# A change to a kernel

A Trainium2 kernel in raw Bass. Each change is traced through the code before it is run; then its result is given, and at the end why.

## The inputs

From the reference program:

~~~python
D_MODEL = 1024
BATCH = 1
SEQ = 256
DEPTH = 2
N_MIXERS = 2
N_LRU_LAYERS = (DEPTH + 1) // 2
N_POOL_LAYERS = DEPTH // 2
D_FF = 11 * D_MODEL // 4
D_RNN = 5 * D_MODEL // 4
LRU_HEADS = 16
LRU_HEAD_DIM = D_RNN // LRU_HEADS
CONV_WIDTH = 4
LRU_C = 8.0
POOL_WINDOWS = (2, 4, 8, 16)
POOL_GROUPS = len(POOL_WINDOWS)
POOL_GROUP_DIM = D_MODEL // POOL_GROUPS
PLE_DIM = 256
RMS_EPS = 1e-6
DA_HEADS = 4
DA_QK_DIM = 64
DA_V_DIM = 2 * DA_QK_DIM
DA_QK_WIDTH = DA_HEADS * 2 * DA_QK_DIM
DA_WIDTH = DA_HEADS * DA_V_DIM
ROPE_THETA = 500000.0
ROT_DIM = DA_QK_DIM // 4
Q_BLOCK = 128
HG_HEADS = 4
HG_K_DIM = 128
HG_V_DIM = 128
HG_K_WIDTH = HG_HEADS * HG_K_DIM
HG_V_WIDTH = HG_HEADS * HG_V_DIM
HG_CHUNK = 64
FFN_HIDDEN = -(-8 * D_MODEL // (3 * 256)) * 256
NORM_EPS = 1e-6
IN_SIZES = (DA_QK_WIDTH, DA_QK_WIDTH, DA_WIDTH,
            HG_K_WIDTH, HG_K_WIDTH, HG_K_WIDTH, HG_V_WIDTH, HG_V_WIDTH,
            D_MODEL, D_MODEL)
IN_WIDTH = sum(IN_SIZES)
def setup_inputs(seed=0):
    out = dict(first_inputs(seed))
    for name, value in second_inputs(seed + 1).items():
        if name != "x":
            out[name + "_2"] = value
    return out
def setup_inputs(seed=0):
    import zlib
    import numpy as np
    out = dict(_drawn_inputs(seed))
    spreads = {}
    factors = {'lru_b_a': 24.319,
     'lru_b_x': 8.0,
     'da_norm_2': 4.692,
     'hg_norm_2': 7.232,
     'ffn_norm_2': 2.906,
     'final_norm_2': 8.271}
    for name, (base, spread) in spreads.items():
        noise = np.random.default_rng([zlib.crc32(name.encode()), seed]).standard_normal(out[name].shape)
        drawn = base * np.exp(spread * noise) if base else spread * noise
        out[name] = __import__('jax').numpy.asarray(drawn.astype(out[name].dtype))
    for name, factor in factors.items():
        out[name] = (out[name] * factor).astype(out[name].dtype)
    return out
~~~

## The kernel

This version passes the check below. Parts that the changes do not touch are left out, as marked.

~~~python
from contextlib import ExitStack
import numpy as np
import concourse.bass as bass
from concourse import mybir
F32 = mybir.dt.float32
F32R = mybir.dt.float32r
I32 = mybir.dt.int32
U8 = mybir.dt.uint8
ALU = mybir.AluOpType
ACT = mybir.ActivationFunctionType
AX_X = mybir.AxisListType.X
P = 128
S = 256
T = S // P
D = 1024
KT = D // P
F = 2816
R = 1280
RT = R // P
# ... lines 20 to 23 left out
FC = 256
CH = F // FC
RAW = 3
RING = 3
AHEAD = 2
HEADS = 4
LEVELS = (128, 64, 32, 16, 8, 4, 2, 1)
POOL_WINDOWS = (2, 4, 8, 16)
ROT = 8
TWO_PI = 6.283185307179586
PI_HI, PI_MID = 6.28125, 0.0019350051879882812
PI_LO = TWO_PI - PI_HI - PI_MID
ROUND = 12582912.0
# ... lines 37 to 42 stand in the diff
L_XB = 2560
L_XC = L_XB + RT * (S + 3) + 2
L_GELU = L_XC + RT * S
L_IG = L_GELU + RT * S
BAND = L_IG + RT * S
POOL_M, POOL_B, POOL_S = 4096, 6144, 7168
Z, Q_B, V_B, A_QK, A_V, G_B, GATE_A, GATE_B = 2048, 4096, 5120, 6144, 8192, 9216, 10240, 12288
# ... lines 50 to 58 left out
def head_pieces():
    out = []
    for head in range(8):
        row = 0
        while row < HD:
# ... lines 64 to 66 left out
            row += n
    return out
def build(nc, a, out):
    ctx = ExitStack()
    def sb(name, shape, dt=F32):
        return ctx.enter_context(nc.sbuf_tensor(name, shape, dt))
    def sem(name):
        return ctx.enter_context(nc.semaphore(name))
    with ctx:
        raw = sb("raw", [P, RAW, BW])
# ... lines 77 to 84 stand in the diff
        gain_col = sb("gain_col", [P, 13, KT])
        ident = sb("ident", [P, P])
        level_mask = sb("level_mask", [P, len(LEVELS), P], U8)
        scr = sb("scr", [P, SCRATCH])
        stat = sb("stat", [P, 132])
        rrow = sb("rrow", [P, S])
        conv_w = sb("conv_w", [P, 4, RT])
        lru_c = sb("lru_c", [P, 4, RT])
        cpos = sb("cpos", [P, 6, RT])
        eps = sb("eps", [P, 2])
# ... lines 95 to 99 left out
        psA = ctx.enter_context(nc.psum_tensor("psA", [P, 4, 512], F32))
        psD = ctx.enter_context(nc.psum_tensor("psD", [P, 4, 512], F32))
        def view(at, *shape):
            n = int(np.prod(shape))
            v = scr[:, at:at + n]
            names = "abcd"[:len(shape)]
            if len(shape) == 1:
                return v
            return v.rearrange(f"p ({' '.join(names)}) -> p {' '.join(names)}", **dict(zip(names[1:], shape[1:])))
        xn = view(XN, T, D)
        tmp_att = view(PROB, T * 512)
        level_words = view(POOL_M, len(LEVELS), P).bitcast(I32)
# ... lines 112 to 117 stand in the diff
        consts_loaded, gain_loaded = sem("consts_loaded"), sem("gain_loaded")
        band_zeroed, band_loaded = sem("band_zeroed"), sem("band_loaded")
        p_loaded, pool_loaded, mix_loaded = sem("p_loaded"), sem("pool_loaded"), sem("mix_loaded")
        ident_loaded, first_gain_loaded, gains_loaded, gains_turned, gains_ready = sem("ident_loaded"), sem("first_gain_loaded"), sem("gains_loaded"), sem("gains_turned"), sem("gains_ready")
        h_ready, ssq_ready, mean_ready, rms_ready = sem("h_ready"), sem("ssq_ready"), sem("mean_ready"), sem("rms_ready")
        hg_ready, turner_ready = sem("hg_ready"), sem("turner_ready")
# ... lines 124 to 129 stand in the diff
        prod_hi_ready, prod_lo_ready = sem("prod_hi_ready"), sem("prod_lo_ready")
        dve_step, act_step = sem("dve_step"), sem("act_step")
        eps_ready, cpos_exp, cpos_ready = sem("eps_ready"), sem("cpos_exp"), sem("cpos_ready")
        xb_ready, xc_ready, gates_done, gates_ready = sem("xb_ready"), sem("xc_ready"), sem("gates_done"), sem("gates_ready")
        tanh_ready, decay_ready, mult_ready = sem("tanh_ready"), sem("decay_ready"), sem("mult_ready")
        gate_in, rows_biased = sem("gate_in"), sem("rows_biased")
        gelu_ready, y_ready, sig_ready = sem("gelu_ready"), sem("y_ready"), sem("sig_ready")
        angles_ready, rope_ready = sem("angles_ready"), sem("rope_ready")
        proj_evac, forget_evac = sem("proj_evac"), sem("forget_evac")
        gap_ready, soft_ready, kk_ready = sem("gap_ready"), sem("soft_ready"), sem("kk_ready")
        lb_in, lb_out = sem("lb_in"), sem("lb_out")
        decay_in, decay_out = sem("decay_in"), sem("decay_out")
        scaled_ready, pair_done, pair_taken = sem("scaled_ready"), sem("pair_done"), sem("pair_taken")
        rec_done, rec_square, rec_sum, rec_rms, rec_ready = sem("rec_done"), sem("rec_square"), sem("rec_sum"), sem("rec_rms"), sem("rec_ready")
        roped, qk_turned, qkT_ready = sem("roped"), sem("qk_turned"), sem("qkT_ready")
        scores_done, max_ready, exp_ready, w_ready = sem("scores_done"), sem("max_ready"), sem("exp_ready"), sem("w_ready")
        w_turned, wT_ready, att_done, att_rows = sem("w_turned"), sem("wT_ready"), sem("att_done"), sem("att_rows")
        att_square, att_sum, att_rms, att_ready = sem("att_square"), sem("att_sum"), sem("att_rms"), sem("att_ready")
        lam_in, lam_exp = sem("lam_in"), sem("lam_exp")
        merged, rows_done = sem("merged"), sem("rows_done")
        stored = sem("stored")
# ... lines 151 to 185 left out
        NP, NL = len(PROJ), len(LEVELS)
# ... lines 187 to 194 left out
        def _(sp):
# ... lines 196 to 198 left out
            def load(n_at, n, src):
                if isinstance(n_at, int):
                    if n_at >= RAW:
                        sp.wait_ge(lo_ready, n_at - RAW + 1)
                else:
                    sp.wait_ge(lo_ready, n_at - (RAW - 1))
                sp.dma_start(dst(n, src), src).then_inc(raw_landed[n % RAW], 16)
            for stage, nxt in zip(plan, plan[1:] + [("end",)]):
                kind = stage[0]
                if kind == "ffn":
# ... lines 209 to 212 left out
                    with sp.Fori(0, (CH - 3) // 2) as j:
                        for e in range(2):
                            up = wg[:, bass.ds((2 * j + (e + 2)) * FC, FC)], wu[:, bass.ds((2 * j + (e + 2)) * FC, FC)]
# ... lines 216 to 249 left out
        def _(pool):
            band = view(BAND, 2, 2, GT, 384)
            pool.memset(scr[:, BAND:BAND + 2 * 2 * GT * 384], 0.0).then_inc(band_zeroed, 1)
            for i, g in enumerate(gains[1:]):
                pool.dma_start(gain_rows[1][i * KT:(i + 1) * KT, :], g.rearrange("(k p) -> k p", p=P)).then_inc(gains_loaded, 16)
# ... lines 255 to 264 left out
            for m, w in enumerate((a["lru_w_a"][0], a["lru_w_x"][0])):
                for head, row, tile, part, cnt in head_pieces():
                    col = head * HD - (tile - 1) * P
                    for g in range(2):
                        pool.dma_start(band[part:part + cnt, m, g, tile, col:col + HD],
                                       w[8 * g + head, row:row + cnt, :]).then_inc(band_loaded, 16)
# ... lines 271 to 273 left out
            for stage, nxt in zip(plan, plan[1:] + [("end",)]):
# ... lines 275 to 285 left out
                if kind == "pool":
# ... lines 287 to 290 left out
                    for t in range(T):
                        pool.tensor_tensor(xn[:, t, :], h[:, t, :], view(POOL_B, D), ALU.add).then_inc(rows_biased, 1)
# ... lines 293 to 299 left out
                if kind == "lru" or kind == "ple" and stage[2] == 0:
                    i = 0 if kind == "lru" else 1
                    pool.wait_ge(h_ready, 2 * T * (updates + 1))
                    pool.dma_start(view(PTOK, T, S), a["p"][i].rearrange("b (t p) d -> p (b t) d", p=P)).then_inc(p_loaded, 16)
                if kind == "lru" or kind == "mix" and stage[1] == 0:
                    l = 0 if kind == "lru" else 1
                    pool.wait_ge(h_ready, 2 * T * (updates + 1))
                    pool.dma_start(view(NRM_DA, 512), a["da_norm_2"][l].rearrange("(o d) -> o d", o=1).broadcast_to([P, 512])).then_inc(mix_loaded, 16)
                    pool.dma_start(view(NRM_HG, 512), a["hg_norm_2"][l].rearrange("(o d) -> o d", o=1).broadcast_to([P, 512])).then_inc(mix_loaded, 16)
                    pool.dma_start(view(LAM, 256), a["da_lambda_2"][l].rearrange("(o i) d -> o (i d)", o=1).broadcast_to([P, 256])).then_inc(mix_loaded, 16)
# ... lines 310 to 316 stand in the diff
        pool_pieces = [(psA[:, q, :].rearrange("p (k s) -> p k s", k=2), (slice(2 * q, 2 * q + 2), slice(0, S))) for q in range(4)]
        def ple_piece():
            return psA[:, 1, :].rearrange("p (k s) -> p k s", k=2), (slice(8, 10), slice(0, S))
        rec_pieces = [(psD[:, c, :].rearrange("p (k s) -> p k s", k=2), (slice(4 + 2 * c, 6 + 2 * c), slice(0, S))) for c in range(2)]
        att_pieces = [(psA[:, 2 + c, :].rearrange("p (k s) -> p k s", k=2), c) for c in range(2)]
        SSQ, MEAN_A, ROOT, MEAN, INV, STEP, NEG, RSTD, SPARE = 0, 4, 6, 96, 98, 100, 102, 104, 106
        SSQ2, SUM2, ROOT2, V2, INV2, STEP2, RSTD1, FACTOR = 112, 116, 118, 120, 122, 124, 126, 128
# ... lines 324 to 327 left out
        def span(v):
            return v.rearrange("p a b -> p (a b)")
        @block.scalar
        def _(act):
# ... lines 332 to 337 left out
            def split(n_at, n):
                if isinstance(n_at, int):
                    act.wait_ge(raw_landed[n % RAW], 16 * (n // RAW + 1))
                    if n >= RING:
                        act.wait_ge(block_used, n - RING + 1)
                else:
                    act.wait_ge(raw_landed[n % RAW], 32 * n_at + 16 * (n // RAW + 1))
                    act.wait_ge(block_used, 6 * n_at + (n - RING + 1))
                act.activation(hi[:, n % RING, :], raw[:, n % RAW, :], ACT.Copy).then_inc(hi_ready, 1)
            def split_first(c):
                cs = slice(c * BW // 2, (c + 1) * BW // 2)
                act.wait_ge(raw_landed[0], 16)
                act.activation(hi[:, 0, cs], raw[:, 0, cs], ACT.Copy).then_inc((first_hi, hi_ready)[c], 1)
# ... lines 351 to 355 left out
            def split_to(n):
                split_through(n + AHEAD)
# ... lines 358 to 390 left out
            def norm_stats(late=False):
                k = st["norm"]
                st["norm"] = k + 1
                act.activation(col(SPARE), eps[:, 1:2], ACT.Sqrt)
                for t in range(T):
                    for c in range(2):
                        if late:
                            act.wait_ge(h_ready, 2 * T * (st["updates"] - st["renorm"] + 1))
                        else:
                            act.wait_ge(h_ready, 2 * T * st["updates"] + 2 * t + c + 1)
                        act.activation(squares[:, c, :], h[:, t, half_of[c]], ACT.Square, accum_out=col(SSQ + 2 * t + c)).then_inc(ssq_ready, 1)
                        if c == 0:
                            act.wait_ge(ssq_ready, 2 * T * k + 2 * t + 1)
                            act.activation(col(MEAN_A + t), col(SSQ + 2 * t), ACT.Identity, bias=eps[:, 0:1], scale=1.0 / D).then_inc(mean_ready, 1)
                    act.wait_ge(ssq_ready, 2 * T * k + 2 * t + 2)
                    act.wait_ge(mean_ready, T * k + t + 1)
                    act.activation(col(ROOT + t), col(SSQ + 2 * t + 1), ACT.Sqrt, bias=col(MEAN_A + t), scale=1.0 / D).then_inc(rms_ready, 1)
                if late:
                    st["rstd"] += 1
                if late and st["renorm"]:
                    st["renorm"] = 0
                    act.wait_ge(hg_ready, 2 * T)
                    for t, c in BY_ROWS:
                        if (t, c) == (1, 0):
                            act.wait_ge(ssq2_ready, 2)
                        act.activation(squares[:, c, :], xn[:, t, half_of[c]], ACT.Square, accum_out=col(SSQ2 + 2 * t + c)).then_inc(ssq2_ready, 1)
                    act.wait_ge(sum2_ready, 1)
                    act.activation(stat[:, ROOT2:ROOT2 + 2], stat[:, SUM2:SUM2 + 2], ACT.Sqrt, bias=eps[:, 0:1], scale=1.0 / D).then_inc(rms2_ready, 1)
# ... lines 419 to 422 left out
            def constants(part):
                if part == 0:
                    act.wait_ge(cpos_exp, 1)
                    act.activation(cpos[:, 1, :], cpos[:, 0, :], ACT.Exp, scale=-1.0).then_inc(cpos_exp, 1)
                if part == 1:
                    act.wait_ge(angles_ready, 1)
                    act.activation(rope[:, 0, :, :], rope[:, 4, :, :], ACT.Sin).then_inc(rope_ready, 1)
                    act.activation(rope[:, 1, :, :], rope[:, 5, :, :], ACT.Sin).then_inc(rope_ready, 1)
                if part == 2:
                    act.wait_ge(lb_in, 1)
                    act.activation(lbt[:, 4, :, :], lbt[:, 3, :, :], ACT.Exp, scale=-1.0).then_inc(lb_out, 1)
                    act.wait_ge(lb_out, 1)
                    act.activation(lbt[:, 5, :, :], lbt[:, 4, :, :], ACT.Ln, bias=eps[:, 1:2]).then_inc(lb_out, 1)
                    act.activation(lbt[:, 6, :, :], lbt[:, 2, :, :], ACT.Sigmoid, scale=-1.0).then_inc(lb_out, 1)
            for stage, nxt in zip(plan, plan[1:] + [("end",)]):
# ... lines 438 to 443 left out
                if kind == "rescale":
                    norm_stats()
                    st["updates"] += 1
                if kind == "pool":
                    norm_stats()
                    split_through(n + 1)
                    for part in pool_pieces:
                        piece(*part, nth=st["gain"])
                    st["gain"] += 1
                    n += 1
# ... lines 454 to 486 stand in the diff
                    st["ffn"] += 1
                    st["rows"] += 3
                    st["updates"] += 1
                if kind == "lru":
                    half = R // FC
                    gelu = view(L_GELU, RT, S)
                    r, ig, th = view(L_R, RT, S), view(L_IG, RT, S), view(L_XB, RT, S)
                    def recurrent_gates(g):
                        for ft in range(g * GT, (g + 1) * GT):
                            act.wait_ge(gates_done, ft + 1)
                            act.activation(r[:, ft, :], psD[:, ft % 4, 0:S], ACT.Sigmoid, bias=lru_c[:, 1, ft:ft + 1]).then_inc(gates_ready, 1)
                            act.activation(ig[:, ft, :], psD[:, ft % 4, S:2 * S], ACT.Sigmoid, bias=lru_c[:, 2, ft:ft + 1]).then_inc(gates_ready, 1)
# ... lines 499 to 535 left out
                    act.wait_ge(block_used, n)
# ... lines 537 to 545 left out
                if kind == "ple":
# ... lines 547 to 554 left out
                    def gate(t, c, n=n, rows_=st["rows"], rstd=st["rstd"]):
                        act.wait_ge(rstd_ready, rstd)
                        if (t, c) == (1, 1):
                            act.wait_ge(block_used, n)
                        else:
                            act.wait_ge(rows_done, rows_ - 3 + 2 * c + t + 1)
                        act.activation(view(SIG, T, D)[:, t, half_of[c]], psD[:, 2 * t + c, :], ACT.Sigmoid, scale=col(RSTD + t)).then_inc(sig_ready, 1)
                    st["gate"] = gate
                    st["updates"] += 1
                if kind == "mix":
# ... lines 565 to 593 left out
                    def take(i):
                        act.wait_ge(pair_done, (NL + 1) * l + i + 2)
                        act.activation(near if i < 0 else cross, pairs, ACT.Copy).then_inc(pair_taken, 1)
                    def exponentials(u):
# ... lines 598 to 601 left out
                        for e in range(4):
                            ps = psA[:, 2 + e // 2, (e % 2) * S:(e % 2 + 1) * S]
                            act.activation(prob[:, e, :], ps, ACT.Exp, bias=stat[:, 48 + e:49 + e], scale=0.125,
                                           accum_out=stat[:, 56 + e:57 + e]).then_inc(exp_ready, 1)
                    def weights_turned(u):
                        act.wait_ge(w_turned, UNITS * l + u + 1)
                        act.activation(view(W_T, 512), psD[:, 2, :], ACT.Copy).then_inc(wT_ready, 1)
                    def rows_out(u):
                        act.wait_ge(att_done, UNITS * l + u + 1)
                        act.activation(view(ATT, T, 512)[:, u // 2, (u % 2) * S:(u % 2 + 1) * S], psD[:, 3, 0:S], ACT.Copy).then_inc(att_rows, 1)
                    for i, (c, first) in enumerate(PROJ):
# ... lines 613 to 617 left out
                        if i in (10, 11):
                            e = i - 10
                            act.wait_ge(qk_turned, 2 * l + e + 1)
                            act.activation(view(QK_T + 1024 * e, 1024), span(psA[:, 2:4, :]), ACT.Copy).then_inc(qkT_ready, 1)
# ... lines 622 to 642 left out
                        if i >= QUERY:
                            act.wait_ge(rstd_ready, st["rstd"])
                            act.wait_ge(block_used, n)
                            j = c - first
                            ps = psA[:, proj_bank(i), :].rearrange("p (f s) -> p f s", f=2)
# ... lines 648 to 670 left out
                    act.activation(tmp2[:, 0:T * 512], span(psD[:, 0:2, :]), ACT.Square).then_inc(rec_square, 1)
# ... lines 672 to 688 left out
        def _(dve):
# ... lines 690 to 695 left out
            def split(n_at, n):
                dve.wait_ge(hi_ready, n_at if n_at is not None else n + 1)
                dve.tensor_tensor(lo[:, n % RING, :], raw[:, n % RAW, :], hi[:, n % RING, :].bitcast(F32), ALU.subtract).then_inc(lo_ready, 1)
# ... lines 699 to 702 left out
            def split_to(n):
                split_through(n + AHEAD)
# ... lines 705 to 777 left out
            def norm_stats(factor=None, row=True):
                for t in range(T):
                    root(t)
                if st["renorm"]:
                    st["renorm"] = 0
                    two = lambda c: stat[:, c:c + 2]
                    step(dve.tensor_copy(two(RSTD1), two(RSTD)))
                    dve.wait_ge(ssq2_ready, 2 * T)
                    pairs = stat[:, SSQ2:SSQ2 + 2 * T].rearrange("p (t c) -> p t c", c=2)
                    step(dve.tensor_reduce(two(SUM2), pairs, AX_X, ALU.add))
                    settle()
                    step(dve.tensor_tensor(two(SUM2), two(SUM2), two(RSTD), ALU.mult))
                    settle()
                    step(dve.tensor_tensor(two(SUM2), two(SUM2), two(RSTD), ALU.mult))
                    settle()
                    dve.memset(stat[:, 14:15], 0.0).then_inc(sum2_ready, 1)
                    for t, c in BY_ROWS:
                        dve.tensor_scalar(h[:, t, half_of[c]], xn[:, t, half_of[c]], col(RSTD1 + t), None, ALU.mult).then_inc(h_ready, 1)
                    dve.wait_ge(rms2_ready, 1)
                    inverse_root(D, 2, SUM2, ROOT2, V2, INV2, STEP2)
                    step(dve.tensor_tensor(two(RSTD), two(RSTD), two(INV2), ALU.mult))
                    settle()
                if factor is not None:
                    step(dve.tensor_scalar(stat[:, FACTOR:FACTOR + 2], stat[:, RSTD:RSTD + 2], factor, None, ALU.mult))
                    settle()
                dve.memset(stat[:, 15:16], 0.0).then_inc(rstd_ready, 1)
                if row:
                    for t in range(T):
                        diagonal_of(t).then_inc(turner_ready, 1)
            def take_row():
                st["row"] = st.get("row", 0) + 1
                dve.wait_ge(row_done, st["row"])
                dve.tensor_copy(rrow[:], psD[:, 0, 0:S]).then_inc(row_ready, 1)
                dve.wait_ge(row_ready, st["row"])
            def take_gains(i):
                cols = span(gain_col[:, gain_cols[i], :])
                dve.wait_ge(gains_turned, i + 1)
                dve.tensor_copy(cols, psD[:, 3, 0:cols.shape[1]]).then_inc(gains_ready, 1)
                dve.wait_ge(gains_ready, i + 1)
                if i:
                    dve.tensor_tensor(gain_col[:, RENORM, :], gain_col[:, RENORM, :], gain_col[:, len(gains) - 1, :], ALU.mult).then_inc(gains_ready, 1)
                    dve.wait_ge(gains_ready, 3)
            def by_row(ps):
                return ps.rearrange("p (f s) -> p f s", s=S), rrow[:].unsqueeze(1).broadcast_to([P, 2, S])
# ... lines 822 to 839 left out
            def head_sums(squares_, square_ready, nth, sum_ready):
                dve.wait_ge(square_ready, nth)
                dve.tensor_reduce(stat[:, 16:24], squares_.rearrange("p (e v) -> p e v", v=P), AX_X, ALU.add).then_inc(sum_ready, 1)
# ... lines 843 to 855 left out
            def constants(part):
# ... lines 857 to 926 left out
            for stage, nxt in zip(plan, plan[1:] + [("end",)]):
# ... lines 928 to 952 left out
                if kind == "pool":
# ... lines 954 to 965 left out
                    def pooled(t, c, n=n):
                        summed(t, c, n, True)
                        y = view(POOL_M, T, D)[:, t, half_of[c]]
                        step(dve.tensor_tensor(y, psD[:, 2 * t + c, :], view(POOL_S, D)[:, half_of[c]], ALU.mult))
                        settle()
                        dve.wait_ge(rows_biased, t + 2)
                        return dve.tensor_tensor(h[:, t, half_of[c]], xn[:, t, half_of[c]], y, ALU.add)
# ... lines 973 to 1020 stand in the diff
                    def fed_forward(t, c, n=n, columns=by_columns(nxt)):
                        summed(t, c, n, columns)
                        return dve.scalar_tensor_tensor(h[:, t, half_of[c]], psD[:, 2 * t + c, :], col(FACTOR + t), h[:, t, half_of[c]], ALU.mult, ALU.add)
                    st["update"], st["early"] = fed_forward, 3
                    st["ffn"] += 1
                    st["updates"] += 1
                if kind == "lru":
                    half = R // FC
                    xb, xc = view(L_XB, RT, S + 3), view(L_XC, RT, S)
                    r, ig, th = view(L_R, RT, S), view(L_IG, RT, S), view(L_XB, RT, S)
# ... lines 1031 to 1033 left out
                    def evacuate(i):
                        dve.wait_ge(block_used, n + 1)
                        ps, row = by_row(psA[:, i % 4, :])
                        if i < half:
                            dve.tensor_tensor(xb[:, 2 * i:2 * i + 2, 3:S + 3], ps, row, ALU.mult).then_inc(xb_ready, 1)
                        else:
                            i2 = 2 * (i - half)
                            dve.tensor_tensor(gelu[:, i2:i2 + 2, :], ps, row, ALU.mult).then_inc(gate_in, 1)
# ... lines 1042 to 1126 left out
                if kind == "mix":
# ... lines 1128 to 1134 left out
                    def take_forget(i):
                        dve.wait_ge(block_used, n)
                        ds = slice(512 * i, 512 * (i + 1))
                        ps, row = by_row(psA[:, proj_bank(i), :])
                        dve.tensor_tensor(z2[:, ds].rearrange("p (f s) -> p f s", s=S), ps, row, ALU.mult).then_inc(forget_evac, 1)
                        dve.wait_ge(forget_evac, 2 * FORGET * l + 2 * i + 1)
                        dve.scalar_tensor_tensor(tmp2[:, ds], z2[:, ds], -1.0, z2[:, ds], ALU.mult, ALU.max).then_inc(forget_evac, 1)
                    def take_query(i):
                        dve.wait_ge(block_used, n)
                        ps, row = by_row(psA[:, proj_bank(i), :])
                        dve.tensor_tensor(view(Q_B + 512 * (i - FORGET), 2, S), ps, row, ALU.mult).then_inc(query_evac, 1)
# ... lines 1146 to 1168 left out
                    def diagonal():
                        dve.wait_ge(kk_ready, 2 * l + 2)
                        settle()
                        dve.tensor_tensor(view(K_SUM, HS), kk2[:, 0:HS], kk2[:, HS:2 * HS], ALU.add).then_inc(scaled_ready, 1)
# ... lines 1173 to 1203 left out
                    def rotate(e):
# ... lines 1205 to 1216 left out
                        dve.tensor_tensor(x2, w, y, ALU.add).then_inc(roped, 1)
# ... lines 1218 to 1240 left out
                    def attention_weights(u):
# ... lines 1242 to 1251 left out
                        for hh in range(2):
                            dve.scalar_tensor_tensor(w_att[:, hh, :], prob[:, 2 + hh, :], stat[:, 72 + hh:73 + hh], w_att[:, hh, :],
                                                     ALU.mult, ALU.add).then_inc(w_ready, 1)
# ... lines 1255 to 1318 left out
                    dve.scalar_tensor_tensor(rec, view(G_B, T * 512), 1.0, rec, ALU.add, ALU.mult).then_inc(rec_ready, 1)
# ... lines 1320 to 1325 left out
                    dve.wait_ge(block_used, n - 2)
# ... lines 1327 to 1329 left out
                    for t in range(T):
                        for c in range(2):
# ... lines 1332 to 1334 left out
                            dve.tensor_tensor(mrg[:, t, half_of[c]], mrg[:, t, half_of[c]], gb[:, t, half_of[c]], ALU.add).then_inc(merged, 1)
# ... lines 1336 to 1353 left out
        def _(pe):
            st = {"norm": 0, "piece": 0, "ffn": 0, "updates": 0, "row": 0, "turns": None}
            def features(n_at, n, to, fresh=False):
                if n == 0:
                    pe.wait_ge(first_lo, 1)
                else:
                    pe.wait_ge(lo_ready, n_at)
                w_hi = hi[:, n % RING, :].rearrange("p (k f) -> p k f", f=FC)
                w_lo = lo[:, n % RING, :].rearrange("p (k f) -> p k f", f=FC)
                for k0, k1 in [(0, 4), (4, 6), (6, 8)] if fresh else [(0, KT)]:
                    if fresh:
                        xT_pieces(1 if k0 == 6 else 2)
                    if n == 0 and k0 == KT // 2:
                        pe.wait_ge(lo_ready, 1)
                    for f in range(2):
                        if fresh and k0 == 0 and f == 1:
                            st["turns"](3)
                        fs = slice(f * P, (f + 1) * P)
                        for k in range(k0, k1):
                            for e, (w, x) in enumerate(((w_hi, xTh), (w_hi, xTl), (w_lo, xTh))):
# ... lines 1374 to 1379 stand in the diff
                w_hi = hi[:, n % RING, :].rearrange("p (k f) -> p k f", f=FC)
                w_lo = lo[:, n % RING, :].rearrange("p (k f) -> p k f", f=FC)
                for t in range(T):
                    ts = slice(t * P, (t + 1) * P)
                    for k in range(KT):
                        for e, (x, w) in enumerate(((xTh, w_hi), (xTh, w_lo), (xTl, w_hi))):
                            last = pe.matmul(to[:, t * FC:(t + 1) * FC], x[:, k, ts], w[:, k, :], start=(k == 0 and e == 0),
                                             stop=(k == KT - 1 and e == 2))
                last.then_inc(block_used, 1)
            def share(n, x_hi, x_lo, to, t, cs, first, final):
                w_hi = hi[:, n % RING, :].rearrange("p (k f) -> p k f", f=D)
                w_lo = lo[:, n % RING, :].rearrange("p (k f) -> p k f", f=D)
# ... lines 1392 to 1398 left out
            def contract(n_at, n, x_hi, x_lo, to, first=False, final=False):
                pe.wait_ge(lo_ready, n_at)
                for t in range(T):
                    last = share(n, x_hi, x_lo, to, t, (0, 1), first, final)
                last.then_inc(block_used, 1)
            def contract_last(n, x, y, to, first=False, y_ready_at=None, nxt=None):
                pe.wait_ge(lo_ready, n + 1)
                if nxt and by_columns(nxt):
# ... lines 1407 to 1409 left out
                    pe.wait_ge(lo_ready, n + 2)
# ... lines 1411 to 1415 left out
                    share(n, *x, to, 1, (1,), first, False).then_inc(block_used, 1)
                    st["turns"](1)
                    share(n + 1, *y, to, 0, (1,), False, True).then_inc(rows_done, 1)
                    share(n + 1, *y, to, 1, (1,), False, True).then_inc(block_used, 1)
# ... lines 1420 to 1423 left out
                pe.wait_ge(lo_ready, n + 2)
# ... lines 1425 to 1428 left out
                share(n, *x, to, 1, (1,), first, False).then_inc(block_used, 1)
                share(n + 1, *y, to, 1, (1,), False, True).then_inc(block_used, 1)
            def xT_rows(k):
                return xTh[:, k:k + 2], xTl[:, k:k + 2]
            def xT_pieces(k):
                st["piece"] += k
                pe.wait_ge(xT_ready, st["piece"])
            def turn(to, rows_, k, t):
                return pe.transpose(to, rows_[:, t, k * P:(k + 1) * P], ident[:])
            def turns_of(nxt, ready):
                parts = ple_pieces if nxt[0] == "ple" else norm_pieces
                def turns(i):
# ... lines 1441 to 1452 left out
            def turn_gains(i):
# ... lines 1454 to 1458 left out
                pe.transpose(psD[:, 3, 0:rows_in.shape[0]], rows_in, ident[0:rows_in.shape[0], 0:rows_in.shape[0]]).then_inc(gains_turned, 1)
            pe.wait_ge(ident_loaded, 16)
            n = 0
            for stage, nxt in zip(plan, plan[1:] + [("end",)]):
# ... lines 1463 to 1468 left out
                if kind == "pool":
# ... lines 1470 to 1480 left out
                    pe.wait_ge(lo_ready, n + 1)
                    w_hi, w_lo = (v[:, n % RING, :].rearrange("p (k f) -> p k f", f=FC) for v in (hi, lo))
                    st["turns"] = turns_of(nxt, 2 * T * (st["updates"] + 1))
                    for t, c in BY_COLUMNS:
# ... lines 1485 to 1492 left out
                        last.then_inc(block_used if (t, c) == (1, 1) else rows_done, 1)
                        if (t, c) == (0, 1):
                            st["turns"](0)
                    st["turns"](1)
                    st["turns"](2)
                    n += 1
                if kind == "ffn":
                    c0 = st["ffn"] * CH
# ... lines 1501 to 1527 stand in the diff
                                last = turn(psA[:, 1, k * S + t * P:k * S + (t + 1) * P], view(PTOK, T, S), k, t)
                        last.then_inc(turned, 1)
                    x, y = ((prod_hi[:, c % 2], prod_lo[:, c % 2]) for c in (CH - 2, CH - 1))
                    contract_last(n + 2, x, y, psD, y_ready_at=c0 + CH, nxt=nxt)
                    n += 4
                    st["ffn"] += 1
                if kind == "lru":
                    half = R // FC
                    band, xc = view(BAND, 2, 2, GT, 384), view(L_XC, RT, S)
# ... lines 1537 to 1570 left out
                if kind == "ple":
                    xT_pieces(1)
                    pe.wait_ge(lo_ready, n + 1)
                    share(n, *xT_rows(KT), psA, 0, (0, 1), True, True)
                    st["turns"](3)
                    share(n, *xT_rows(KT), psA, 1, (0, 1), True, True).then_inc(block_used, 1)
# ... lines 1577 to 1585 left out
                if kind == "mix":
# ... lines 1587 to 1591 left out
                    def pair(i):
                        k0 = (NL + 1) * l
                        pe.wait_ge(scaled_ready, k0 + i + 2)
                        if i < 0:
                            pe.wait_ge(query_evac, 2 * l + 2)
                        if i >= 0:
                            pe.wait_ge(pair_taken, k0 + i + 1)
                        q, k_ = (q_b, view(K_SUM, HEADS, S)) if i < 0 else (tmp2[:, 0], tmp2[:, 1])
                        ps = psD[:, 0:2, :].rearrange("p b (e s) -> p (b e) s", s=P)
# ... lines 1601 to 1689 left out
                    pe.wait_ge(lo_ready, n + 1)
# ... lines 1691 to 1697 left out
                    share(n, prod_hi[:, 1], prod_lo[:, 1], psA, 1, (0, 1), False, True).then_inc(block_used, 1)
# ... lines 1699 to 1711 left out
                    pe.wait_ge(lo_ready, n + 1)
# ... lines 1713 to 1715 left out
                    share(n, *xT_rows(0), psD, 1, (0, 1), True, False).then_inc(block_used, 1)
# ... lines 1717 to 1758 left out
~~~

## The check

Each version is built for the chip and then run in the instruction-level simulator with its race detector on. The run must end, and the outputs must be finite and agree with the reference within bounds. A version can fail by a data race, a semaphore race, a deadlock, NaN or inf, wrong values, a read of memory that it has not written, or a refusal by the build. The simulator fills memory that was never written with NaN and refuses most reads of bytes that still belong to an earlier tile.

## Change 1, to the kernel above

~~~diff
--- before.py
+++ after.py
@@ -37,6 +37,7 @@
 LAM_INIT = [0.8 - 0.6 * float(np.exp(-0.3 * l)) for l in range(2)]
 XN = 0
 SIL, PROD = 2048, 3072
+GATE_L, UP_L, UP = 0, 512, 1024
 SIG = 2048
 PTOK = 8192
 L_R = 0
@@ -77,8 +78,8 @@
         hi = sb("hi", [P, RING, BW], F32R)
         lo = sb("lo", [P, RING, BW], F32R)
         h = sb("h", [P, T, D])
-        xTh = sb("xTh", [P, RT, S], F32R)
-        xTl = sb("xTl", [P, RT, S], F32R)
+        xT = sb("xT", [P, RT, 2, S], F32R)
+        xTh, xTl = xT[:, :, 0, :], xT[:, :, 1, :]
         prod_hi = sb("prod_hi", [P, 2, 2, S], F32R)
         prod_lo = sb("prod_lo", [P, 2, 2, S], F32R)
         gain = sb("gain", [P, D])
@@ -112,6 +113,7 @@
         turner = view(TURNER, T, P)
         squares = view(SQUARES, 512).bitcast(mybir.dt.bfloat16).rearrange("p (c d) -> p c d", c=2)
         sil, prod = view(SIL, 2, 2 * S), view(PROD, 2, 2 * S)
+        gate_l, up_l, up = view(GATE_L, 2, S), view(UP_L, 2, S), view(UP, 2, 2, S)
         raw_landed = [sem(f"raw_landed{i}") for i in range(RAW)]
         hi_ready, lo_ready, block_used = sem("hi_ready"), sem("lo_ready"), sem("block_used")
         x_loaded = [sem(f"x_loaded{t}") for t in range(T)]
@@ -124,6 +126,7 @@
         rstd_ready, row_done, row_ready, z_ready = sem("rstd_ready"), sem("row_done"), sem("row_ready"), sem("z_ready")
         ssq2_ready, sum2_ready, rms2_ready = sem("ssq2_ready"), sem("sum2_ready"), sem("rms2_ready")
         query_evac = sem("query_evac")
+        gate_l_ready, up_l_ready, gate_summed, up_summed = sem("gate_l_ready"), sem("up_l_ready"), sem("gate_summed"), sem("up_summed")
         first_hi, first_lo = sem("first_hi"), sem("first_lo")
         turned, xTh_ready, xT_ready = sem("turned"), sem("xTh_ready"), sem("xT_ready")
         silu_ready, prod_ready = sem("silu_ready"), sem("prod_ready")
@@ -310,7 +313,7 @@
         def rows_of(ps, t, c, k0=0, k1=4):
             return (ps[:, 0:P * (k1 - k0)].rearrange("p (k s) -> p k s", k=k1 - k0),
                     (slice(4 * c + k0, 4 * c + k1), slice(t * P, (t + 1) * P)))
-        norm_pieces = [rows_of(psA[:, 0, :], 0, 0), rows_of(psA[:, 2, :], 1, 0), rows_of(psA[:, 1, :], 0, 1),
+        norm_pieces = [rows_of(psA[:, 0, :], 0, 0), rows_of(psA[:, 2, :], 1, 0), rows_of(psD[:, 0, :], 0, 1),
                        rows_of(psA[:, 3, :], 1, 1, 0, 2), rows_of(psA[:, 2, :], 1, 1, 2, 4)]
         ple_pieces = [rows_of(psD[:, 2 * t + c, :], t, c) for t, c in BY_COLUMNS]
         merge_pieces = [rows_of(psA[:, 2 * t + c, :], t, c) for t, c in BY_ROWS]
@@ -454,33 +457,60 @@
                     st["rows"] += 3
                     st["updates"] += 1
                 if kind == "ffn":
-                    def gated(c_at, c):
+                    def gate_half(used):
+                        act.wait_ge(block_used, used)
+                        act.activation(gate_l, psA[:, 0:2, S:2 * S], ACT.Copy).then_inc(gate_l_ready, 1)
+                    def up_half(used):
+                        act.wait_ge(block_used, used)
+                        act.activation(up_l, psA[:, 2:4, S:2 * S], ACT.Copy).then_inc(up_l_ready, 1)
+                    def silu(c_at, c):
                         act.wait_ge(z_ready, c_at + 1)
                         act.activation(sil[:, c % 2, :], sil[:, c % 2, :], ACT.Silu).then_inc(silu_ready, 1)
+                    def prod_high(c_at, c):
                         act.wait_ge(prod_ready, c_at + 1)
                         act.activation(span(prod_hi[:, c % 2]), prod[:, c % 2, :], ACT.Copy).then_inc(prod_hi_ready, 1)
                     c0 = st["ffn"] * CH
-                    for b in range(5):
-                        split_to(n)
-                        if b == 0:
-                            norm_stats(late=True)
-                        if b in (1, 3):
-                            gated(c0 + b // 2, b // 2)
-                        if b == 4 and st["ffn"] < 3:
-                            constants(st["ffn"])
-                        n += 1
+                    split_to(n)
+                    gate_half(n + 1)
+                    norm_stats(late=True)
+                    n += 1
+                    up_half(n + 1)
+                    split_to(n)
+                    n += 1
+                    split_to(n)
+                    gate_half(n + 1)
+                    silu(c0, 0)
+                    prod_high(c0, 0)
+                    n += 1
+                    split_to(n)
+                    up_half(n + 1)
+                    silu(c0 + 1, 1)
+                    prod_high(c0 + 1, 1)
+                    n += 1
+                    split_to(n)
+                    if st["ffn"] < 3:
+                        constants(st["ffn"])
+                    n += 1
                     with act.Fori(0, (CH - 3) // 2) as j:
                         for b in range(6):
                             split(j, n + b + AHEAD)
+                            if b % 3 == 0:
+                                gate_half(6 * j + (n + b + 1))
+                                silu(2 * j + (c0 + 2 + b // 3), b // 3)
                             if b % 3 == 1:
-                                gated(2 * j + (c0 + 2 + b // 3), b // 3)
+                                up_half(6 * j + (n + b + 1))
+                                prod_high(2 * j + (c0 + 2 + b // 3), b // 3)
                     n += 3 * (CH - 3)
                     st["split"] += 3 * (CH - 3)
                     for b in range(4):
                         if b < 3:
                             split_to(n)
+                        if b == 0:
+                            gate_half(n + 1)
+                            silu(c0 + CH - 1, CH - 1)
                         if b == 1:
-                            gated(c0 + CH - 1, CH - 1)
+                            up_half(n + 1)
+                            prod_high(c0 + CH - 1, CH - 1)
                         if b == 2 and nxt[0] == "ple":
                             piece(*ple_piece())
                         n += 1
@@ -973,48 +1003,68 @@
                     st["update"], st["early"] = pooled, 3
                     st["updates"] += 1
                 if kind == "ffn":
-                    def scaled_gate(c, used):
-                        dve.wait_ge(block_used, used)
-                        ps, row = by_row(psA[:, c % 2, :])
-                        dve.tensor_tensor(sil[:, c % 2, :].rearrange("p (f s) -> p f s", s=S), ps, row, ALU.mult).then_inc(z_ready, 1)
+                    both = lambda v: v.rearrange("p (f s) -> p f s", s=S)
+                    def gate_sum(c_at, c):
+                        dve.wait_ge(gate_l_ready, c_at + 1)
+                        dve.tensor_tensor(both(sil[:, c % 2, :]), psA[:, 0:2, 0:S], gate_l, ALU.add).then_inc(gate_summed, 1)
+                    def scaled_gate(c_at, c):
+                        dve.wait_ge(gate_summed, c_at + 1)
+                        v, row = by_row(sil[:, c % 2, :])
+                        dve.tensor_tensor(v, v, row, ALU.mult).then_inc(z_ready, 1)
+                    def up_sum(c_at, c):
+                        dve.wait_ge(up_l_ready, c_at + 1)
+                        dve.tensor_tensor(up[:, c % 2], psA[:, 2:4, 0:S], up_l, ALU.add).then_inc(up_summed, 1)
                     def gated(c_at, c):
-                        dve.wait_ge(silu_ready, c_at)
-                        dve.tensor_tensor(prod[:, c % 2, :], sil[:, c % 2, :], psA[:, 2 + c % 2, :], ALU.mult).then_inc(prod_ready, 1)
-                        dve.wait_ge(prod_hi_ready, c_at)
+                        dve.wait_ge(silu_ready, c_at + 1)
+                        dve.wait_ge(up_summed, c_at + 1)
+                        dve.tensor_tensor(prod[:, c % 2, :], sil[:, c % 2, :], span(up[:, c % 2]), ALU.mult).then_inc(prod_ready, 1)
+                        dve.wait_ge(prod_hi_ready, c_at + 1)
                         dve.tensor_tensor(span(prod_lo[:, c % 2]), prod[:, c % 2, :], span(prod_hi[:, c % 2]).bitcast(F32), ALU.subtract).then_inc(prod_lo_ready, 1)
                     c0 = st["ffn"] * CH
-                    for b in range(5):
-                        split_to(n)
-                        if b == 0:
-                            norm_stats(factor=stage[4])
-                        if b == 1:
-                            take_row()
-                            if st["ffn"] == 0:
-                                take_gains(1)
-                        if b in (1, 3):
-                            scaled_gate(b // 2, n)
-                            dve.wait_ge(block_used, n + 1)
-                            gated(c0 + b // 2 + 1, b // 2)
-                        if b == 4 and st["ffn"] < 3:
-                            constants(st["ffn"])
-                        n += 1
+                    split_to(n)
+                    gate_sum(c0, 0)
+                    norm_stats(factor=stage[4])
+                    n += 1
+                    up_sum(c0, 0)
+                    split_to(n)
+                    n += 1
+                    split_to(n)
+                    take_row()
+                    if st["ffn"] == 0:
+                        take_gains(1)
+                    scaled_gate(c0, 0)
+                    gate_sum(c0 + 1, 1)
+                    gated(c0, 0)
+                    n += 1
+                    scaled_gate(c0 + 1, 1)
+                    split_to(n)
+                    up_sum(c0 + 1, 1)
+                    gated(c0 + 1, 1)
+                    n += 1
+                    split_to(n)
+                    if st["ffn"] < 3:
+                        constants(st["ffn"])
+                    n += 1
                     with dve.Fori(0, (CH - 3) // 2) as j:
                         for b in range(6):
                             split(6 * j + (n + b + AHEAD + 1), n + b + AHEAD)
                             if b % 3 == 0:
-                                scaled_gate(b // 3, 6 * j + (n + b + 1))
+                                gate_sum(2 * j + (c0 + 2 + b // 3), b // 3)
+                                scaled_gate(2 * j + (c0 + 2 + b // 3), b // 3)
                             if b % 3 == 1:
-                                dve.wait_ge(block_used, 6 * j + (n + b + 1))
-                                gated(2 * j + (c0 + 3 + b // 3), b // 3)
+                                up_sum(2 * j + (c0 + 2 + b // 3), b // 3)
+                                gated(2 * j + (c0 + 2 + b // 3), b // 3)
                     n += 3 * (CH - 3)
                     st["split"] += 3 * (CH - 3)
                     for b in range(4):
                         if b < 3:
                             split_to(n)
+                        if b == 0:
+                            gate_sum(c0 + CH - 1, CH - 1)
+                            scaled_gate(c0 + CH - 1, CH - 1)
                         if b == 1:
-                            scaled_gate(CH - 1, n)
-                            dve.wait_ge(block_used, n + 1)
-                            gated(c0 + CH, CH - 1)
+                            up_sum(c0 + CH - 1, CH - 1)
+                            gated(c0 + CH - 1, CH - 1)
                         if b == 2 and nxt[0] == "ple":
                             piece(*ple_piece())
                         n += 1
@@ -1374,6 +1424,36 @@
                                 last = pe.matmul(to[:, f * S:(f + 1) * S], w[:, k, fs], x[:, k, :],
                                                  start=(k == 0 and e == 0 and not (fresh and f)),
                                                  stop=(k == KT - 1 and e == 2 and not (fresh and f == 0)))
+                last.then_inc(block_used, 1)
+            def feature_pairs(n_at, n, bank, fresh=False):
+                w_hi = hi[:, n % RING, :].rearrange("p (k f) -> p k f", f=FC)
+                w_lo = lo[:, n % RING, :].rearrange("p (k f) -> p k f", f=FC)
+                def high(f, k0, k1):
+                    for k in range(k0, k1):
+                        pe.matmul(psA[:, bank + f, :], w_hi[:, k, f * P:(f + 1) * P], xT[:, k].rearrange("p e s -> p (e s)"),
+                                  start=(k == 0), stop=False)
+                def low(f, k0, k1):
+                    for k in range(k0, k1):
+                        last = pe.matmul(psA[:, bank + f, 0:S], w_lo[:, k, f * P:(f + 1) * P], xTh[:, k, :],
+                                         start=False, stop=(k == KT - 1))
+                    return last
+                for k0, k1 in [(0, 4), (4, 6), (6, 8)] if fresh else [(0, KT)]:
+                    if fresh:
+                        xT_pieces(1 if k0 == 6 else 2)
+                    if n:
+                        pe.wait_ge(hi_ready, n_at)
+                    else:
+                        pe.wait_ge(hi_ready if k0 else first_hi, 1)
+                    high(0, k0, k1)
+                    if fresh and k0 == 0:
+                        st["turns"](3)
+                    high(1, k0, k1)
+                    if n:
+                        pe.wait_ge(lo_ready, n_at)
+                    else:
+                        pe.wait_ge(lo_ready if k0 else first_lo, 1)
+                    low(0, k0, k1)
+                    last = low(1, k0, k1)
                 last.then_inc(block_used, 1)
             def tokens(n_at, n, to):
                 pe.wait_ge(lo_ready, n_at)
@@ -1501,27 +1581,32 @@
                     def down(n_at, n, c_at, c, first=False):
                         pe.wait_ge(prod_lo_ready, c_at)
                         contract(n_at, n, prod_hi[:, c % 2], prod_lo[:, c % 2], psD, first)
-                    features(n + 1, n, psA[:, 0, :], fresh=True)
-                    features(n + 2, n + 1, psA[:, 2, :])
+                    def gates(n_at, n, c_at, fresh=False):
+                        pe.wait_ge(gate_summed, c_at)
+                        feature_pairs(n_at, n, 0, fresh)
+                    def ups(n_at, n, c_at):
+                        pe.wait_ge(up_summed, c_at)
+                        feature_pairs(n_at, n, 2)
+                    feature_pairs(n + 1, n, 0, fresh=True)
+                    feature_pairs(n + 2, n + 1, 2)
+                    gates(n + 3, n + 2, c0 + 1)
                     row_of_scales()
                     if st["ffn"] == 0:
                         turn_gains(1)
-                    features(n + 3, n + 2, psA[:, 1, :])
-                    features(n + 4, n + 3, psA[:, 3, :])
+                    ups(n + 4, n + 3, c0 + 1)
                     down(n + 5, n + 4, c0 + 1, 0, first=True)
                     n += 5
                     with pe.Fori(0, (CH - 3) // 2) as j:
                         for e in range(2):
-                            pe.wait_ge(prod_ready, 2 * j + (c0 + e + 1))
-                            features(6 * j + (n + 3 * e + 1), n + 3 * e, psA[:, e, :])
-                            features(6 * j + (n + 3 * e + 2), n + 3 * e + 1, psA[:, 2 + e, :])
+                            gates(6 * j + (n + 3 * e + 1), n + 3 * e, 2 * j + (c0 + e + 2))
+                            ups(6 * j + (n + 3 * e + 2), n + 3 * e + 1, 2 * j + (c0 + e + 2))
                             down(6 * j + (n + 3 * e + 3), n + 3 * e + 2, 2 * j + (c0 + e + 2), 1 + e)
                     n += 3 * (CH - 3)
-                    pe.wait_ge(prod_ready, c0 + CH - 2)
-                    features(n + 1, n, psA[:, 0, :])
-                    features(n + 2, n + 1, psA[:, 2, :])
+                    gates(n + 1, n, c0 + CH - 1)
+                    ups(n + 2, n + 1, c0 + CH - 1)
                     pe.wait_ge(prod_lo_ready, c0 + CH - 1)
                     if nxt[0] == "ple":
+                        pe.wait_ge(gate_summed, c0 + CH)
                         pe.wait_ge(p_loaded, 16 * (nxt[2] + 1))
                         for t in range(T):
                             for k in range(2):
~~~

### Trace

1. Hunks in order.
- Constants: GATE_L 0, UP_L 512 and UP 1024 in scr.
- Buffers: xTh and xTl become slices of one xT [P,10,2,256].
- Views: gate_l, up_l [P,2,256] and up [P,2,2,256].
- Semaphores: gate_l_ready, up_l_ready, gate_summed, up_summed.
- norm_pieces: the third piece moves from psA bank 1 to psD bank 0.
- ACT ffn: gate_half and up_half copy the S:2S halves; silu and prod_high are split.
- DVE ffn: gate_sum and up_sum add the halves, and scaled_gate works in SBUF.
- PE: feature_pairs uses 512-column moving operands; gates and ups wait on the sums; the ple path gets a gate_summed wait.

2. Shapes and space. xT holds the same 10*2*256 words as the two old tensors. gate_l covers scr 0..511, up_l 512..1023, up 1024..2047, and sil starts at 2048, so they are disjoint. `xT[:, k].rearrange("p e s -> p (e s)")` is a contiguous run of 512 F32R values. The output is one bank of 512 fp32, which the Trainium skill's PSUM page sets as the limit. `xTh[:, k, :]` keeps unit step inside. A hidden flattening of xTh across k would no longer be contiguous; no printed line does that.

3. Arithmetic. `high` puts w_hi*xTh in columns 0..255 and w_hi*xTl in 256..511; `low` adds w_lo*xTh to 0..255. The sum of the halves holds the same three products as before. Banks: gate f=0 in psA0 and f=1 in psA1; up in psA2 and psA3. sil is [f,s] flattened, matching `psA[:, 0:2, 0:S]`. Up stays unscaled as before, and FACTOR supplies its row scale.

4. Do the accumulate bits survive? `start=(k == 0)` on the 512-wide matmul clears and writes the whole bank; every later one has start=False on set bits. In the fresh case f=0 and f=1 use different banks, so the second start clears nothing of the first. Columns 256..511 never see stop=True themselves. The PSUM page says last_mm has no observable effect, and the old fresh path also stopped on just one half of a bank. This closes.

5. Fresh banks. The first `xT_pieces(2)` covers pieces in psA0 and psA2. Then high(0) writes psA0, already read. turns(3) is issued, then high(1) writes psA1. The old third piece sat in psA1 and would have collided; it now uses psD0. Is psD0 free? It holds the previous (0,0) output, read before h_ready for (0,0); the piece transposes h(0,1), a later DVE update. The exact waits in turns are left out. row_of_scales writes psD0 after all five pieces have been awaited in the fresh block. In ffn, `take_row` reads psD0 before the first down can start, since down waits prod_lo_ready. Up for chunk 0 writes psA2 and psA3 after all pieces.

6. First trips, base n0, c0. PE blocks: n0 gate0, n0+1 up0, n0+2 gate1 (gate_summed>=c0+1), row, n0+3 up1 (up_summed>=c0+1), n0+4 down0 (prod_lo>=c0+1). ACT: hi n0+2, gate_half on block_used n0+1, norm_stats, up_half on n0+2, hi n0+3, hi n0+4 (block_used n0+2), gate_half n0+3, silu0, prod_high0, hi n0+5 (n0+3), up_half n0+4, silu1, prod_high1. DVE: gate_sum0, norm_stats, up_sum0, lo n0+3, lo n0+4, take_row, scaled_gate0, gate_sum1, gated0, scaled_gate1, lo n0+5, up_sum1, gated1.
Does a circle exist? gate_sum1 needs gate_half at n0+3, which stands before silu0 on ACT and needs only gate_sum0. lo n0+5 needs hi n0+5, which needs prod_high0, hence gated0, earlier on DVE. scaled_gate1 precedes it. norm_stats on ACT and DVE each follow the block n0 work, whose PE part waits on neither. No circle.

7. Loop, CH=11, four trips, n=n0+5. At j=0, b=0: ACT hi n0+7 waits block_used n0+5, meaning down0 finished; its prod_lo came in step 6. gate_half waits n0+6. DVE lo waits hi_ready n0+8, then gate_sum c0+2 into sil[0]. b=1: hi n0+8 waits n0+6, up_half n0+7, prod_high c0+2. b=2: hi n0+9 waits n0+7. b=3: hi n0+10 waits n0+8, down1; gate3 into sil[1]. PE gates for chunk 2 wait gate_summed c0+2, all of chunks 0 and 1. A middle trip, j=2: gates chunk 6 wait c0+6, and parity 0 agrees. j=3, e=1: chunk 9 waits c0+9, down is chunk 8. Counts agree.

8. Tail, n=n0+29. gates wait c0+10, ups c0+10. ACT uses gate_half(n+1), then after n+=1 up_half(n+1), the two blocks. Chunk 10 has parity 0; prod_hi[0] was last read by down8, block n0+28, before up_half's wait. contract_last takes chunks 9 and 10. For ple, `pe.wait_ge(gate_summed, c0 + CH)` orders both readers of psA1 before the transposes; DVE gate_sum itself followed ACT's read.

9. Single buffers. gate_l for chunk c+1 is written after block_used of a block whose PE wait was gate_summed for c, so DVE has finished reading. up_l is the same with up_summed. up[c%2] and sil[c%2] are rewritten two chunks later, past gated's wait on prod_hi_ready, which implies the multiplication completed. The Vector page warns of same-engine read-after-write: gate_sum to scaled_gate is closed by `dve.wait_ge(gate_summed, c_at + 1)`, and up_sum to gated by the up_summed wait. Each sum has one PSUM input and one SBUF input, which is legal. ACT reads of banks 0-1 never meet PE or DVE there; banks 2-3 likewise.

10. First block, n=0. PE waits first_hi, first_lo, then hi_ready and lo_ready >= 1 for k0=4 and 6. first_hi covers the first half of BW, k 0..3, which matches. For n>0, hi_ready n_at counts one per block. Inside Fori the value is 6j + constant, as lo_ready was.

11. Old tenants of scr 0..2047. xn lies there. Pool's xn is read by `pooled` before h_ready, hence before xT_ready and block_used. lru's r also precedes. Late renorm reads xn after gate_half would have overwritten it: is renorm pending in an ffn? The plan lines are left out. hg_ready is awaited at an absolute 2T, so it happens once; the second model's parameters begin with a mixer, so the likely consumer is mix. squares cannot overlap xn, since renorm writes one while reading the other. Where gain_rows and TURNER lie is also left out. No printed line puts a live tenant there.

12. Weighing. No printed line yields a race, a circle or a wrong count. The riskiest new access is ACT's write of gate_l over xn and over the prior chunk's half; the chunk part is closed by PE's `pe.wait_ge(gate_summed, c_at)`, the xn part by the h_ready to block_used chain. Remaining doubt is the unseen layout and renorm placement. The forecast is a pass.

Verdict before the run: it passes the check (chance of passing: 77 in 100).

### Result

The version passed the check. It also gave the right result on a Trainium2 chip.

## Why change 1 passed

A near version failed with a data race:

~~~text
PsumBankConflict: PSUM bank conflict (core 0): Activation READ(psA) and the earlier PE WRITE(psA) both use PSUM bank 1, partitions 0-31, and nothing orders them: the earlier instruction is PE instruction #32 and engine Activation is only synchronized with PE instructions through #13.
Prior Instruction I-5469 :  PE Matmult out=[dt.float32@psA_set+512:[[2048, 128], [1, 256]]] in=[dt.float32r@xT_set+1024:[[5120, 128], [1, 256]], dt.float32r@lo_set+640:[[6144, 128], [1, 128]]] start_tensor_calc=False stop_tensor_calc=False tile_size=(128, 128) tile_position=(0, 0) 
[cut]
~~~

From that version to this one:

~~~diff
--- before.py
+++ after.py
@@ -314,5 +314,5 @@
             return (ps[:, 0:P * (k1 - k0)].rearrange("p (k s) -> p k s", k=k1 - k0),
                     (slice(4 * c + k0, 4 * c + k1), slice(t * P, (t + 1) * P)))
-        norm_pieces = [rows_of(psA[:, 0, :], 0, 0), rows_of(psA[:, 2, :], 1, 0), rows_of(psA[:, 1, :], 0, 1),
+        norm_pieces = [rows_of(psA[:, 0, :], 0, 0), rows_of(psA[:, 2, :], 1, 0), rows_of(psD[:, 0, :], 0, 1),
                        rows_of(psA[:, 3, :], 1, 1, 0, 2), rows_of(psA[:, 2, :], 1, 1, 2, 4)]
         ple_pieces = [rows_of(psD[:, 2 * t + c, :], t, c) for t, c in BY_COLUMNS]
~~~

The place most likely to break is the fresh first gate block. The kernel before the change ran `features(n + 1, n, psA[:, 0, :], fresh=True)`, so both feature halves shared bank 0 and the third transpose piece could wait in psA bank 1. `feature_pairs(n + 1, n, 0, fresh=True)` puts f=1 in bank 1, and it starts there after `xT_pieces(2)`, which awaits only the first two of five pieces.

The near version kept `rows_of(psA[:, 1, :], 0, 1)`. Its message names a PE write at psA+512, which is bank 1. The operands xT+1024 and lo+640 give k=2 and f=1, so the write belongs to `low(1, 0, 4)`. The Activation reader is cut off. It is likely the copy of that third piece, since Activation is synchronized only through PE #13 while the write is #32.

This version has `rows_of(psD[:, 0, :], 0, 1)`, so no norm piece uses bank 1. Pieces in banks 2 and 3 are safe because all five (2 + 2 + 1) are awaited before the up block.

The deciding rule is the Trainium skill's PSUM page: two engines must not access one bank and quadrant at once. The message reports the same conflict.

The trace in hindsight. The forecast was right. Step 5 decided it: "The old third piece sat in psA1 and would have collided; it now uses psD0" is the near version's failure and its cure. The counts in steps 6 to 8 hold on recount, including n0+29 for the tail and block n0+28 for down8.

Step 5's claim that psD bank 0 is free rested partly on the left-out body of `turns`. Step 11 guessed at the plan, the renorm placement and the layout of squares and TURNER. The pass settles these doubts for the simulated run, and the correct chip result agrees.

To carry over. When a change spreads an accumulation over more PSUM banks, list every transpose piece still parked in those banks and check that PE awaits its copy before the first matmul there, counting pieces per wait.
